# A change to a kernel

A Trainium2 kernel in Tile. Each change is traced through the code before it is run; then its result is given, and at the end why.

## The inputs

From the reference program:

~~~python
D_MODEL = 1024
BATCH = 1
SEQ = 512
DEPTH = 2
HEAD_DIM = 64
N_SB_HEADS = 4
N_MOBA_HEADS = 4
N_MLA_HEADS = 4
N_NSA_HEADS = 4
N_MEM_HEADS = 4
MEM_LEN = 256
BRANCH_W = 4 * HEAD_DIM
N_BRANCHES = 5
Q_BLOCK = 128
MOBA_BLOCK = 256
MOBA_TOPK = 3
MLA_Q_RANK = 256
MLA_KV_RANK = 128
MLA_NOPE = 64
MLA_ROPE = 32
MLA_V = 64
ROPE_THETA = 10000.0
NSA_CMP_LEN = 32
NSA_CMP_STRIDE = 16
NSA_SEL_LEN = 64
NSA_TOPN = 16
NSA_WINDOW = 512
NSA_PHI_HIDDEN = 128
N_GROUPS = 4
EXPERTS_PER_GROUP = 4
N_EXPERTS = N_GROUPS * EXPERTS_PER_GROUP
D_EXPERT = 256
TOPK_IN_GROUP = 2
DEEPNORM_ALPHA = (2.0 * DEPTH) ** 0.25
DEEPNORM_BETA = (8.0 * DEPTH) ** -0.25
LN_EPS = 1e-5
RMS_EPS = 1e-6
NEG = -1e30
BIG = 1e30
IN_TOTAL = sum(IN_SIZES)
IN_SPLITS = tuple(int(c) for c in np.cumsum(IN_SIZES)[:-1])
kernel_name = 'hybrid_gated_sparse_mixers_hmoe'
~~~

The reference program's inputs, by name, type and shape:

~~~text
x: float32 [1, 512, 1024]
mem: float32 [1, 256, 1024]
w_in: float32 [2, 1024, 2860]
g_cq: float32 [2, 256]
g_ckv: float32 [2, 128]
w_uq: float32 [2, 256, 384]
w_ukv: float32 [2, 128, 512]
nsa_pe: float32 [2, 32, 64]
w_phi_k1: float32 [2, 2048, 128]
w_phi_k2: float32 [2, 128, 64]
w_phi_v1: float32 [2, 2048, 128]
w_phi_v2: float32 [2, 128, 64]
w_mem_kv: float32 [2, 1024, 512]
w_br: float32 [2, 5, 256, 1024]
w_gate: float32 [2, 5, 1024, 1024]
b_gate: float32 [2, 5, 1024]
w_out: float32 [2, 1024, 1024]
ln1_g: float32 [2, 1024]
ln1_b: float32 [2, 1024]
w_rg: float32 [2, 1024, 4]
b_rg: float32 [2, 4]
w_re: float32 [2, 4, 1024, 4]
b_re: float32 [2, 4, 4]
w_up: float32 [2, 16, 1024, 512]
w_down: float32 [2, 16, 256, 1024]
ln2_g: float32 [2, 1024]
ln2_b: float32 [2, 1024]
~~~

## The kernel

This version passes the check below. Parts that the changes do not touch are left out, as marked.

~~~python
import math
from contextlib import ExitStack
import numpy as np
import concourse.bass as bass
import concourse.tile as tile
from concourse import mybir
F32 = mybir.dt.float32
F32R = mybir.dt.float32r
BF16 = mybir.dt.bfloat16
I32 = mybir.dt.int32
U32 = mybir.dt.uint32
AF = mybir.ActivationFunctionType
ALU = mybir.AluOpType
AX = mybir.AxisListType
P = 128
D = 1024
S = 512
NT = 4
KT = 8
DEPTH = 2
MEM = 256
ALPHA = (2.0 * DEPTH) ** 0.25
LN_EPS = 1e-5
RMS_EPS = 1e-6
NCMP = 31
BIGN = 1e33
CAP = 112
NE = 16
DE = 256
SLOPES = [2.0 ** (-2.0 * (h + 1)) for h in range(4)]
def host_constants():
    p = np.arange(P, dtype=np.float64)[:, None]
    u = np.arange(S, dtype=np.float64)[None, :]
    dist = p + 384.0 - u
    c = {}
    c["strip"] = np.where(dist >= 0, dist, BIGN).astype(np.float32)
    cs = np.full((P, NT, 32), BIGN, np.float32)
    n = np.arange(NCMP, dtype=np.float64)[None, :]
    for i in range(NT):
        d = 128 * i + p - (16 * n + 31)
        cs[:, i, :NCMP] = np.where(d >= 0, d, BIGN)
    c["cstrip"] = cs
    half = 16
    freqs = np.power(np.float32(10000.0), -np.arange(half, dtype=np.float32) / np.float32(half)).astype(np.float32)
    ang = np.arange(S, dtype=np.float32)[None, :] * freqs[:, None]
    cos, sin = np.cos(ang).astype(np.float32), np.sin(ang).astype(np.float32)
    r = np.concatenate([cos, cos, -sin, sin], 0)
    c["rope"] = np.concatenate([r, r], 0)
    m = np.zeros((P, 2, P), np.float32)
    m[:, 0] = np.eye(P)
    m[:, 1] = np.triu(np.ones((P, P)), 1)
    q = np.arange(P)
    c["mask"] = np.where(np.arange(P + 1)[None, :] <= q[:, None], 0.0, -1e30).astype(np.float32)
    c["mats"] = m
    v = np.zeros((P, 48), np.float32)
    v[:, 0] = q >= 31
    v[:, 32:48] = np.arange(16, 0, -1) / 64.0
    v[:, 8:24] = float(CAP) * np.arange(16)
    v[:, 24:28] = SLOPES
    c["vec"] = v
    c["iota"] = np.tile(np.arange(CAP, dtype=np.float32), (P, 1))
    return c
class Trunk:
    def __init__(self, tc, A, C, out, dbg=None, upto=None):
        self.tc, self.nc, self.A, self.C, self.out = tc, tc.nc, A, C, out
        self.dbg, self.upto = dbg or {}, upto
        self.uid = 0
    def nm(self, s):
        self.uid += 1
        return f"{s}_{self.uid}"
    def dump(self, name, ap):
        if name in self.dbg:
            self.nc.sync.dma_start(self.dbg[name], ap)
    def sb(self, pool, shape, tag, dt=F32):
        return pool.tile(shape, dt, tag=tag, name=self.nm(tag))
    def ps(self, tag, shape=(P, 512)):
        return self.pp[tag].tile(list(shape), F32, tag=tag, name=self.nm(tag))
    def hi(self, out, in_, scale=None, eng="act"):
        nc = self.nc
        if eng == "act":
            if scale is None:
                nc.scalar.copy(out, in_)
            elif isinstance(scale, float):
                nc.scalar.activation(out, in_, AF.Copy, scale=scale)
            else:
                nc.scalar.activation(out, in_, AF.Copy, scale=scale)
        else:
            if scale is None:
                nc.vector.tensor_copy(out, in_)
            else:
                nc.vector.tensor_scalar(out, in_, scale, None, ALU.mult)
    def lo(self, out, in_, hi, scale=None, eng="dve"):
        nc = self.nc
        e = nc.vector if eng == "dve" else nc.gpsimd
        if scale is None:
            e.tensor_tensor(out, in_, hi.bitcast(F32), ALU.subtract)
        else:
            e.scalar_tensor_tensor(out, in_, scale, hi.bitcast(F32), ALU.mult, ALU.subtract)
    def mm(self, out, lhsT, rhs, start, stop):
        self.nc.tensor.matmul(out, lhsT, rhs, start=start, stop=stop)
    def mm3(self, out, ah, al, bh, bl, start, stop):
        self.mm(out, ah, bh, start, False)
        self.mm(out, ah, bl, False, False)
        self.mm(out, al, bh, False, stop)
    def tr(self, out, in_, k=P):
        self.nc.tensor.transpose(out, in_, self.ident[:k, :k])
    def load_w(self, src, shape, tag="rw", pool=None):
        t = self.sb(pool or self.wp, [P, 1024 if tag == "rw" else 256], tag)
        n = 1
        for x in shape:
            n *= x
        v = t[:, :n]
        if len(shape) == 2:
            v = v.rearrange("p (a b) -> p a b", a=shape[0])
        if src is not None:
            self.nc.sync.dma_start(v, src)
        return v
    def split_w(self, raw, tag="wh", eng="dve", pool=None):
        a, b = raw.shape[1:]
        n = a * b if tag == "bh" else 1024
        t = self.sb(pool or self.wp, [P, 2, n], tag, F32R)
        h, l = (t[:, i, : a * b].rearrange("p (a b) -> p a b", a=a) for i in range(2))
        self.hi(h, raw)
        self.lo(l, raw, h, eng=eng)
        return h, l
    def cols(self, w, c0, n):
        return w[:, c0 : c0 + n].rearrange("(k p) c -> p k c", p=P)
    def fm_tile(self, wh, wl, M=P, N=S, x=None, cut=1):
        o = self.ps("f")
        xh, xl = (self.xh, self.xl) if x is None else x
        for c in range(cut):
            n = slice(c * N // cut, (c + 1) * N // cut)
            for k in range(KT):
                for m, (a, b) in enumerate(((wh, xh), (wh, xl), (wl, xh))):
                    self.nc.tensor.matmul(o[:M, n], a[:, k, :M], b[:, k, n], start=c + k + m == 0, stop=k == KT - 1 and m == 2,
                                          skip_group_check=cut > 1)
        return o
    def fm_chunk(self, w, c0, use, n=2, cut=1):
        for j in range(n):
            h, l = self.split_w(self.load_w(self.cols(w, c0 + j * P, P), (KT, P)))
            use(j, self.fm_tile(h, l, cut=cut))
            yield
    def tm_chunk(self, w, c0, use, x=None, nt=NT, outer="k"):
# ... lines 144 to 146 left out
        def part(g, kk, t):
            if g not in hl:
                hl[g] = self.split_w(self.load_w(w[512 * g : 512 * g + 512, c0 : c0 + 256].rearrange("(k p) c -> p k c", p=P), (4, 256)))
            h, l = hl[g]
            k = 4 * g + kk
            sl = slice(t * P, (t + 1) * P)
            d = o[t // 2][:, 256 * (t % 2) : 256 * (t % 2) + 256]
            for m, (a, b) in enumerate(((xh, h), (xh, l), (xl, h))):
                self.nc.tensor.matmul(d, a[:, k, sl], b[:, kk, :], start=k == 0 and m == 0 and t % 2 == 0,
                                      stop=k == KT - 1 and m == 2, skip_group_check=True)
        its = [(g, kk) for g in range(2) for kk in range(4)]
        if outer == "k":
# ... lines 159 to 161 left out
        for t in range(nt):
# ... lines 163 to 166 left out
            yield
    H2 = (slice(0, 64), slice(64, 128))
    def q_stack(self, ps, rows, scale):
        q = self.sb(self.ap, [P, S], "qk", F32R)
        other = self.H2[rows.start == 0]
        self.hi(q[rows, :], ps[rows, :S], scale)
        self.lo(q[other, :], ps[rows, :S], q[rows, :], scale)
        return q
    def k_pair(self, ps, n=S):
        kh = [self.sb(self.ap, [P, S], "qk", F32R) for _ in range(2)]
        kl = self.sb(self.ap, [P, S], "qk", F32R)
        for r, k in zip(self.H2, kh):
            other = self.H2[r.start == 0]
            self.hi(k[r, :n], ps[r, :n])
            self.hi(k[other, :n], ps[r, :n])
            self.lo(kl[r, :n], ps[r, :n], k[r, :n])
        return [(kh[0], kl, self.H2[0]), (kh[1], kl, self.H2[1])]
    def v_split(self, ps, nh=4):
        v = self.sb(self.ap, [P, nh, P], "v", F32R)
        src = ps[:, : nh * 64].rearrange("p (h d) -> p h d", d=64)
        self.hi(v[:, :, 0:64], src)
        self.lo(v[:, :, 64:128], src, v[:, :, 0:64])
        return v
    def score_block(self, i, L, passes, strip, slope=1.0, gate=None, causal=False):
        nc = self.nc
        s = self.ps("s")
        sl = slice(i * P, (i + 1) * P)
        n = len(passes)
        for j, (qq, kk) in enumerate(passes):
            self.mm(s[:, :L], qq(sl), kk(slice(0, L)), j == 0, j == n - 1)
        if causal:
            nc.vector.tensor_tensor(s[:, sl], s[:, sl], self.mask[:, :P], ALU.subtract)
        e = self.sb(self.ap, [P, 516], "ne")
        st = self.sb(self.ap, [P, 4], "st")
# ... lines 201 to 214 left out
    def to_pt(self, e, nb, dst):
        t = self.ps("pt")
        for b in range(nb):
            self.tr(t[:, b * P : (b + 1) * P], e[:, b * P : (b + 1) * P])
        src = t[:, : nb * P].rearrange("p (b q) -> p b q", q=P)
        h, l = dst
        self.hi(h, src)
        self.lo(l, src, h)
    def pv_out(self, pv, o32, at):
        tmp = self.sb(self.ap, [P, S], "ot")
        self.nc.scalar.copy(tmp[0:64, :], pv[64:128, :S])
        self.nc.vector.tensor_tensor(o32[at, :], pv[0:64, :S], tmp[0:64, :], ALU.add)
    def o_split(self, o32):
        o = self.sb(self.gp, [P, 2, S], "oh", F32R)
        h, l = o[:, 0, :], o[:, 1, :]
        self.hi(h, o32)
        self.lo(l, o32, h)
        return h, l
    def o_tile(self):
        return self.sb(self.gp, [P, S], "oo")
    def pt_tiles(self):
        h = self.sb(self.ap, [P, 13 * P], "pth", F32R)
        l = self.sb(self.ap, [P, 13 * P], "ptl", F32R)
        return h, l
    def causal_dst(self, pt, i, rev=False):
        out = []
        for t in pt:
            v = t.rearrange("p (c q) -> p c q", q=P)
            a = v[:, i : i + 3 * i + 1 : 3, :]
            out.append(a)
        return out
    def causal_pv(self, pv, pt, vt, start, stop):
        for j in range(NT):
            n = S - P * j
            c0 = (j + 3 * j) * P
            for m, t in enumerate(pt):
                self.mm(pv[:, P * j : S], vt(j), t[:, c0 : c0 + n], start and j == 0 and m == 0, stop and j == NT - 1 and m == 1)
    def causal_head(self, passes, vt, strip=0, slope=1.0):
        pt = self.pt_tiles()
        for i in range(NT):
            L = P * (i + 1)
            e = self.score_block(i, L, passes, self.strip[:, 384 - P * i : 512] if strip == 0 else None, slope, causal=strip == 1)
            self.to_pt(e, i + 1, self.causal_dst(pt, i))
        pv = self.ps("pv")
        self.causal_pv(pv, pt, vt, True, True)
        return pv
    def std_passes(self, q, k, qr=None):
        kh, kl, r = k
        return [(lambda sl: q[:, sl], lambda sl: kh[:, sl]), (lambda sl: q[r, sl], lambda sl: kl[r, sl])]
    def mem_kv(self, l):
        A = self.A
        self.mk, self.mv = [], []
        mt = [self.sb(self.ap, [P, 2, MEM], "qk", F32R) for _ in range(KT)]
        for t in range(2):
            raw = self.load_w(A["mem"][0, t * P : (t + 1) * P, :], (D,))
            for g in range(2):
                x = self.ps(("pt", "s")[t])
                for j in range(4):
                    k = 4 * g + j
                    self.tr(x[:, j * P : (j + 1) * P], raw[:, k * P : (k + 1) * P])
                for j in range(4):
                    h = mt[4 * g + j][:, 0, t * P : (t + 1) * P]
# ... lines 277 to 281 left out
        for _ in self.tm_chunk(w, 256, lambda t, ps: self.mv.append(self.v_split(ps)), x, 2):
# ... lines 283 to 289 left out
        def __init__(self, tiles):
            self.tiles = tiles
        def __getitem__(self, at):
            return self.tiles[at[1]][:, at[2]]
    def mem_q(self, l, cut=1):
        self.mq = []
        def use(j, ps):
            for r in self.H2:
                self.mq.append(self.q_stack(ps, r, -0.125))
        yield from self.fm_chunk(self.A["w_in"][l], 2604, use, cut=cut)
# ... lines 300 to 317 left out
    def sb_v(self, l, outer="k"):
        self.sv = []
        yield from self.tm_chunk(self.A["w_in"][l], 512, lambda t, ps: self.sv.append(self.v_split(ps)), outer=outer)
# ... lines 321 to 323 left out
        def useq(j, ps):
            for r in self.H2:
                self.sq.append(self.q_stack(ps, r, 0.125))
        def usek(j, ps):
            self.sk += self.k_pair(ps)
        for _ in self.fm_chunk(w, 0, useq):
            pass
        yield
        for _ in self.fm_chunk(w, 256, usek):
            pass
        yield
    def sb_att(self, l, out):
        nc = self.nc
        for pr in range(2):
            o32 = self.o_tile()
            out.append(o32)
            for hh in range(2):
# ... lines 341 to 343 left out
                for i in range(NT):
                    L = P * (i + 1)
# ... lines 346 to 366 left out
        def useq(j, ps):
            for r in self.H2:
                self.bq.append(self.q_stack(ps, r, -0.125 / SLOPES[len(self.bq)]))
        def usek(j, ps):
            self.bk += self.k_pair(ps)
        for _ in self.fm_chunk(w, 768, useq):
            pass
        yield
        for _ in self.fm_chunk(w, 1024, usek):
            pass
        yield
        for _ in self.tm_chunk(w, 1280, lambda t, ps: self.bv.append(self.v_split(ps))):
            pass
        yield
    def moba_att(self, l, out):
        for pr in range(2):
            o32 = self.o_tile()
            out.append(o32)
            for hh in range(2):
                h = 2 * pr + hh
                q, k = self.bq[h], self.bk[h]
                pv = self.causal_head(self.std_passes(q, k), lambda j: self.bv[j][:, h, :], 0, SLOPES[h])
                self.pv_out(pv, o32, self.H2[hh])
                yield
            self.dump(f"o_moba{pr}_{l}", o32)
    def mla_qkv(self, l):
        nc, A = self.nc, self.A
        w = A["w_in"][l]
        SC = -(96.0 ** -0.5)
# ... lines 396 to 418 left out
        u = self.sb(self.wp, [P, 2, 1024], "wh", F32R)
# ... lines 420 to 436 left out
        gp = self.ps("s")
# ... lines 438 to 445 left out
        def normed(c, js):
            rb = self.ps("s")
            for t in range(NT):
                self.tr(rb[:, t * P : (t + 1) * P], rk[:, c + 2 * t : c + 2 * t + 1].to_broadcast([P, P]))
            for j in js:
                x, g = cq[j], self.pcol[:, 40 + j : 41 + j]
                nc.vector.tensor_tensor(x, x, rb, ALU.mult)
                cc[j] = self.sb(self.ap, [P, 2, S], "cp", F32R)
                self.hi(cc[j][:, 0, :], x, g)
                self.lo(cc[j][:, 1, :], x, cc[j][:, 0, :], g)
# ... lines 456 to 511 left out
    def mla_att(self, l, out):
        for pr in range(2):
            o32 = self.o_tile()
            out.append(o32)
            for hh in range(2):
                h = 2 * pr + hh
                (qa, qb), (ka, kb) = self.lq[h], self.lk[h]
                K = slice(0, 96)
# ... lines 520 to 537 left out
        def tile_of(c0, c1):
            raw = self.load_w(None, (KT, P))
            nc.sync.dma_start(raw[:, :, 0:64], self.cols(w, 2208 + c0, 64))
            nc.sync.dma_start(raw[:, :, 64:128], self.cols(w, 2208 + c1, 64))
            return self.fm_tile(*self.split_w(raw))
# ... lines 543 to 614 left out
        def useq(j, ps):
            for r in self.H2:
                self.nq.append(self.q_stack(ps, r, -0.125 / SLOPES[len(self.nq)]))
        for _ in self.fm_chunk(w, 1952, useq):
# ... lines 619 to 697 left out
    def setup(self):
        nc, C = self.nc, self.C
        cp = self.cp
        def ld(name, shape, src=None, tag=None):
            t = cp.tile(shape, F32, tag=tag or name, name=tag or name)
            nc.sync.dma_start(t, C[name] if src is None else src)
            return t
        self.ident = ld("mats", [P, P], C["mats"][:, 0, :], "ident")
        self.zeros = cp.tile([P, 1], F32, tag="zeros", name="zeros")
        nc.vector.memset(self.zeros, 0.0)
        self.ones = cp.tile([P, 2], F32, tag="ones", name="ones")
        nc.vector.memset(self.ones, 1.0)
        self.mhalf = cp.tile([P, 16], F32, tag="mhalf", name="mhalf")
        nc.vector.memset(self.mhalf, -0.5)
        self.onesb = cp.tile([P, P], BF16, tag="onesb", name="onesb")
        nc.vector.memset(self.onesb, 1.0)
        self.trib = cp.tile([P, P], BF16, tag="trib", name="trib")
        self.gate = cp.tile([P, NT, 12], F32, tag="gate", name="gate")
        self.ld = ld
    def setup_rest(self):
        C, ld = self.C, self.ld
        self.mask = ld("mask", [P, P + 1])
        self.strip = ld("strip", [P, S])
        self.vec = ld("vec", [P, 48])
        self.prio = self.vec[:, 32:48]
        self.cstrip = ld("cstrip", [P, NT, 32])
        self.rope = ld("rope", [P, S])
        tri = self.sb(self.base, [P, P], "mg")
        self.nc.sync.dma_start(tri, C["mats"][:, 1, :])
        self.nc.vector.tensor_copy(self.trib, tri)
# ... lines 728 to 735 left out
        ps = self.ps("f")
# ... lines 737 to 741 left out
    def x_tile(self, src, t, tag="f"):
        for g in range(2):
            x = self.ps(tag)
            for j in range(4):
                self.tr(x[:, j * P : (j + 1) * P], src[:, (4 * g + j) * P : (4 * g + j + 1) * P])
            v = x.rearrange("p (k q) -> p k q", q=P)
            h = self.xh[:, 4 * g : 4 * g + 4, t * P : (t + 1) * P]
            self.hi(h, v)
            self.lo(self.xl[:, 4 * g : 4 * g + 4, t * P : (t + 1) * P], v, h)
    @staticmethod
    def weave(*parts):
        at = sorted(((j + 0.5 + 0.01 * i) / n, i) for i, (g, n) in enumerate(parts) for j in range(n))
        for _, i in at:
            next(parts[i][0], None)
        for g, _ in parts:
            for _ in g:
                pass
    def start(self, l):
        A = self.A
# ... lines 761 to 800 left out
    def new_x(self):
        self.xh = self.sb(self.base, [P, KT, S], "xh", F32R)
        self.xl = self.sb(self.base, [P, KT, S], "xl", F32R)
    def fill_rows(self, n, after):
        with self.tc.issue_after(after.ins):
            self.nc.gpsimd.dma_start(self.xd[n * CAP : (n + 1) * CAP, :].rearrange("p (a c) -> p a c", c=S),
                                     self.rope[:CAP].unsqueeze(1).to_broadcast([CAP, 2, S]))
    def norm(self, st, eps=LN_EPS):
        nc = self.nc
        mv = self.sb(self.rp, [P, 4], "mv")
        nc.vector.bn_aggr(mv[:, 0:2], st)
        nc.vector.tensor_scalar(mv[:, 1:2], mv[:, 1:2], eps, None, ALU.add)
        nc.gpsimd.tensor_tensor(mv[:, 2:3], mv[:, 1:2], self.mhalf[:, 0:1], ALU.pow)
        nc.vector.tensor_scalar(mv[:, 0:1], mv[:, 0:1], -1.0, None, ALU.mult)
        nc.vector.tensor_tensor(mv[:, 3:4], mv[:, 0:1], mv[:, 2:3], ALU.mult)
        return mv[:, 0:1], mv[:, 2:3], mv[:, 3:4]
    def affine(self, out, x, gb):
        self.nc.vector.tensor_tensor(out, x, gb[0], ALU.mult)
        self.nc.gpsimd.tensor_tensor(out, out, gb[1], ALU.add)
    def ln_params(self, which, l, pool, tag):
        t = self.sb(pool, [P, 2, D], tag)
        for j, n in enumerate(("g", "b")):
            self.nc.scalar.dma_start(t[:, j, :], self.A[f"ln{which}_{n}"][l].unsqueeze(0).to_broadcast([P, D]))
        return t[:, 0, :], t[:, 1, :]
    def w_out(self, l, h_dram):
# ... lines 826 to 829 left out
        pieces = [(p, k) for p in range(2) for k in range(KT)]
        wt = {}
        def weights(n):
            while len(wt) < min(n, len(pieces)):
                p, k = pieces[len(wt)]
                tag, pool = self.hl_slot()
                h, lw = self.split_w(self.load_w(w[k * P : (k + 1) * P, :], (1, D)), tag, "pool" if (p, k) in self.wo_pool else "dve", pool)
                wt[p, k] = h[:, 0, :], lw[:, 0, :]
# ... lines 838 to 845 left out
        with tc.tile_pool(name=f"hr{l}", bufs=1, reuse_waits="tile") as hrp:
            hrp = self.bufs(hrp)
            hrs, todo = {}, []
            def rows(t):
                hrs[t] = self.sb(hrp, [P, D], "hr")
                nc.scalar.dma_start(hrs[t], h_dram[t * P : (t + 1) * P, :])
            def tick(n=1):
                for x in list(todo):
                    x[0] -= n
                    while x[0] <= 0:
                        d = next(x[1], None)
                        if d is None:
                            todo.remove(x)
                            break
                        x[0] = d
            for p in range(2):
                ts = (2 * p, 2 * p + 1)
                o = {(t, half): self.ps("pv" if t % 2 and half else "f") for t in ts for half in range(2)}
                def mul(t, half, k):
                    c = slice(512 * half, 512 * half + 512)
                    sl = slice(t * P, (t + 1) * P)
                    self.mm3(o[t, half], mh[:, k, sl], ml[:, k, sl], wt[p, k][0][:, c], wt[p, k][1][:, c], k == 0, k == KT - 1)
                    tick()
# ... lines 869 to 880 left out
                for t in ts:
# ... lines 882 to 893 left out
                    if p == 0:
                        rows(t + 2)
            while todo:
                tick()
    def rows_done(self, t, o, hr, gb, pool):
# ... lines 899 to 902 left out
        for half in range(2):
            c = slice(512 * half, 512 * half + 512)
            nc.vector.scalar_tensor_tensor(hr[:, c], hr[:, c], ALPHA, o[half], ALU.mult, ALU.add)
            nc.vector.bn_stats(st[:, half, :], hr[:, c])
# ... lines 907 to 909 left out
        for half in range(2):
            self.logits(lp, xT[half], half)
        nmu, r, shift = self.norm(st)
        lg = self.lg[:, t, :]
        nc.vector.scalar_tensor_tensor(lg, self.rb[:, 1, :], nmu, lp[:, :20], ALU.mult, ALU.add)
        nc.vector.scalar_tensor_tensor(lg, lg, r, self.rb[:, 0, :], ALU.mult, ALU.add)
        nc.scalar.activation(hr, hr, AF.Identity, bias=shift, scale=r)
        for n in ((slice(0, D),) if t < NT - 1 else (slice(512, D), slice(0, 512))):
            e = nc.vector if n.stop == 512 else nc.gpsimd
            e.tensor_tensor(hr[:, n], hr[:, n], gb[0][:, n], ALU.mult)
# ... lines 920 to 922 left out
        if t == NT - 1:
            self.xT = self.sb(self.base, [P, 2, 2, KT, CAP], "xh", F32R)
            self.yb = self.sb(self.base, [P, 4, D], "xl")
            self.iota = self.yb[:, 1, 0:CAP]
            nc.scalar.dma_start(self.iota, self.C["iota"])
            self.xp, self.one = {}, self.yb[:, 0, : 2 * NT * CAP].rearrange("p (e t s) -> p e t s", e=2, t=NT)
            self.own_rows(0, range(NT - 1))
        self.places(t, mb)
# ... lines 931 to 933 left out
    def router_w(self, l, pool):
# ... lines 935 to 937 left out
        for g in range(4):
            nc.scalar.dma_start(raw[:, :, 4 + 4 * g : 8 + 4 * g], A["w_re"][l, g].rearrange("(k p) e -> p k e", p=P))
        rb = self.sb(pool, [P, 20], "h1T")
        nc.scalar.dma_start(rb[:, 0:4], A["b_rg"][l].unsqueeze(0).to_broadcast([P, 4]))
        nc.scalar.dma_start(rb[:, 4:20], A["b_re"][l].rearrange("g e -> (g e)").unsqueeze(0).to_broadcast([P, 16]))
        self.wr = self.sb(pool, [P, KT, 20], "wr")
        nc.vector.tensor_tensor(self.wr, raw, self.pcol[:, 43:51].unsqueeze(2).to_broadcast([P, KT, 20]), ALU.mult)
        o = self.ps("s")
        for k in range(KT):
            self.mm(o[:, :20], self.pcol[:, 51 + k : 52 + k].to_broadcast([P, P]), raw[:, k, :], k == 0, k == KT - 1)
        for k in range(KT):
            self.mm(o[:, 32:52], self.ones[:, 0:1].to_broadcast([P, P]), self.wr[:, k, :], k == 0, k == KT - 1)
        self.rb = self.sb(pool, [P, 2, 20], "rb")
        nc.vector.tensor_tensor(self.rb[:, 0, :], o[:, :20], rb, ALU.add)
        nc.vector.tensor_copy(self.rb[:, 1, :], o[:, 32:52])
    def logits_in(self, x, half, pool):
        xT = self.sb(pool, [P, 4, P], "h1T")
        ps = self.ps("s")
        for j in range(4):
            k = 4 * half + j
            self.tr(ps[:, j * P : (j + 1) * P], x[:, k * P : (k + 1) * P])
        self.nc.scalar.copy(xT, ps.rearrange("p (k q) -> p k q", q=P))
        return xT
    def logits(self, o, xT, half):
        for j in range(4):
            k = 4 * half + j
            self.mm(o[:, :20], xT[:, j, :], self.wr[:, k, :], k == 0, k == KT - 1)
    def route_start(self):
        rp = self.rp
        self.lg = self.sb(rp, [P, NT, 20], "lg")
        self.gm = self.sb(rp, [P, NT], "gm")
        self.ev = self.sb(rp, [P, NT, 2], "ev")
        self.M = self.sb(rp, [P, NT, 2, 16], "M")
        self.own = self.sb(rp, [P, NT, 16], "own")
        self.sidx = self.sb(rp, [P, NT, 2], "sidx", I32)
        self.cb = self.sb(rp, [P, NT + 1, 16], "cb", BF16)
        self.nc.vector.memset(self.cb[:, 0, :], 0.0)
        self.scat = []
    def first_max(self, v, mx):
        V = self.nc.vector
        k = self.sb(self.rp, [P, 5], "gk")
        V.tensor_reduce(mx, v, AX.X, ALU.max)
        V.scalar_tensor_tensor(k[:, 0:4], v, mx, self.prio[:, 12:], ALU.is_equal, ALU.mult)
        V.tensor_reduce(k[:, 4:5], k[:, 0:4], AX.X, ALU.max)
        return k
    def route(self, t, lg):
        rp, V = self.rp, self.nc.vector
# ... lines 985 to 988 left out
        V.tensor_tensor(el.rearrange("p (g e) -> p g e", g=4), lg[:, 4:20].rearrange("p (g e) -> p g e", g=4),
                        goh.unsqueeze(2).to_broadcast([P, 4, 4]), ALU.add)
        M, v, z = self.M[:, t], self.sb(rp, [P, 2, 8], "v8"), self.sb(rp, [P, 2, 16], "z")
        V.max(v[:, 0], el)
# ... lines 993 to 995 left out
        for c in range(2):
            V.tensor_scalar(M[:, c], z[:, 1], v[:, 1, c : c + 1], None, ALU.is_equal)
        V.tensor_copy(self.ev[:, t], v[:, 0, 0:2])
        mb = self.sb(rp, [P, 16], "mb", BF16)
# ... lines 1000 to 1002 left out
    def places(self, t, mb):
        nc, rp = self.nc, self.rp
        V = nc.vector
        M = self.M[:, t]
        rk = self.ps("pt")
        self.mm(rk[:, :16], self.onesb, self.cb[:, t, :], True, False)
        self.mm(rk[:, :16], self.trib, mb, False, True)
        slot, tmp = self.sb(rp, [P, 16], "slot"), self.sb(rp, [P, 2, 16], "rtmp")
        rank = tmp[:, 0]
        V.tensor_scalar(slot, rk[:, :16], float(self.cap), 65536.0, ALU.is_ge, ALU.mult)
        V.tensor_tensor(rank, rk[:, :16], self.vec[:, 8:24], ALU.add)
        V.tensor_tensor(slot, slot, rank, ALU.add)
        V.scalar_tensor_tensor(self.own[:, t], mb, -65536.0, slot, ALU.mult, ALU.add)
        si = self.sb(rp, [P, 2], "si")
        V.tensor_tensor(tmp, M, slot.unsqueeze(1).to_broadcast([P, 2, 16]), ALU.mult)
        V.tensor_reduce(si, tmp, AX.X, ALU.add)
        self.routed = V.tensor_copy(self.sidx[:, t, :], si)
        for c in range(2):
            i = nc.gpsimd.indirect_dma_start(
                out=self.xd[:, :], out_offset=bass.IndirectOffsetOnAxis(ap=self.sidx[:, t, c : c + 1], axis=0),
                in_=self.h1[:, t, :], in_offset=None, bounds_check=NE * CAP - 1, oob_is_err=False)
            for o in self.scat:
                self.tc.declare_no_dep(i.ins, o.ins, reason="rows of other tokens")
            self.scat.append(i)
    def route_rest(self):
        nc, rp = self.nc, self.rp
        V = nc.vector
        tot = self.ps("pt")
        self.mm(tot[:, :16], self.onesb, self.cb[:, NT, :], True, True)
        cnt = self.sb(rp, [P, 2], "cnt")
        V.tensor_reduce(cnt[:, 0:1], tot[:, :16], AX.X, ALU.max)
# ... lines 1034 to 1037 left out
        w = self.sb(rp, [P, 8, NT, 2], "rw")
        V.tensor_tensor(tmp, self.M, self.own.unsqueeze(2).to_broadcast([P, NT, 2, 16]), ALU.mult)
        V.tensor_reduce(w[:, 0], tmp, AX.X, ALU.add)
        V.tensor_tensor(tm2, self.M.rearrange("p t c e -> p (t c) e"), self.vec[:, 8:24].unsqueeze(1).to_broadcast([P, NT * 2, 16]), ALU.mult)
        V.tensor_reduce(w[:, 1], tm2, AX.X, ALU.add)
        V.tensor_scalar(w[:, 3], w[:, 0], 0.0, None, ALU.is_ge)
# ... lines 1044 to 1046 left out
        self.gidx = self.sb(rp, [P, NT, 2], "gidx", I32)
        V.tensor_scalar(w[:, 2], w[:, 2], float((NE - 1) * CAP - 1), None, ALU.min)
        V.tensor_copy(self.gidx, w[:, 2])
        eg = self.sb(rp, [P, NT, 4], "eg")
        V.tensor_tensor(eg, self.lg[:, :, 0:4], self.gm.unsqueeze(2).to_broadcast([P, NT, 4]), ALU.subtract)
        nc.scalar.activation(eg, eg, AF.Exp)
        V.tensor_reduce(w[:, 4, :, 0], eg, AX.X, ALU.add)
        e = w[:, 5]
        V.tensor_tensor(e, self.ev, self.ev[:, :, 0:1].to_broadcast([P, NT, 2]), ALU.subtract)
        nc.scalar.activation(e, e, AF.Exp)
        V.tensor_reduce(w[:, 4, :, 1], e, AX.X, ALU.add)
        V.tensor_tensor(w[:, 6, :, 0], w[:, 4, :, 0], w[:, 4, :, 1], ALU.mult)
        V.reciprocal(w[:, 6, :, 0], w[:, 6, :, 0])
        V.tensor_tensor(e, e, w[:, 6, :, 0:1].to_broadcast([P, NT, 2]), ALU.mult)
        wo = w[:, 7]
        self.wc = self.sb(rp, [P, NT, 2], "wc")
        V.tensor_scalar(e, e, 1.0 / ALPHA, None, ALU.mult)
        V.tensor_tensor(wo, e, w[:, 3], ALU.mult)
        V.tensor_tensor(self.wc, e, wo, ALU.subtract)
        V.tensor_tensor(w[:, 1], self.wc, self.M[:, :, :, NE - 1], ALU.mult)
        V.tensor_tensor(self.wc, self.wc, w[:, 1], ALU.subtract)
        self.we = self.sb(rp, [P, NT], "we")
        V.tensor_reduce(self.we, w[:, 1], AX.X, ALU.add)
        V.tensor_tensor(tmp, self.M, wo.unsqueeze(3).to_broadcast([P, NT, 2, 16]), ALU.mult)
        self.ow = self.sb(rp, [P, NT, 16], "ow")
        V.tensor_tensor(self.ow, tmp[:, :, 0], tmp[:, :, 1], ALU.add)
    def swiglu(self, ps, pool, tag, n=P):
        nc = self.nc
        t = self.sb(pool, [P, DE], tag)[:n]
        nc.scalar.activation(t, ps[:n, :DE], AF.Tanh, scale=0.5)
        nc.vector.scalar_tensor_tensor(t, t, 1.0, ps[:n, :DE], ALU.add, ALU.mult)
        nc.vector.tensor_tensor(t, t, ps[:n, DE : 2 * DE], ALU.mult)
        return t
    def past_capacity(self, l):
        nc, A = self.nc, self.A
        for t in range(NT):
            h1T = self.yb[:, 3, :].rearrange("p (k q) -> p k q", k=KT)
            w1 = self.yb[:, 1, :]
            for g in range(2):
                ps = self.ps("f")
                for j in range(4):
                    self.tr(ps[:, j * P : (j + 1) * P], self.h1[:, t, (4 * g + j) * P : (4 * g + j + 1) * P])
                nc.scalar.copy(h1T[:, 4 * g : 4 * g + 4, :], ps.rearrange("p (k q) -> p k q", q=P))
            for e in range(NE):
                up = self.ps("f")
                for j in range(4):
                    w = w1.rearrange("p (k f) -> p k f", k=2)
                    nc.sync.dma_start(w, A["w_up"][l, e, 256 * j : 256 * j + 256, :].rearrange("(k p) f -> p k f", p=P))
                    for k in range(2):
                        self.mm(up, h1T[:, 2 * j + k, :], w[:, k, :], j + k == 0, j + k == 4)
                hh = self.swiglu(up, self.gp, "gt")
                tp = self.ps("pv")
                for j in range(2):
                    self.tr(tp[:, j * P : (j + 1) * P], hh[:, j * P : (j + 1) * P])
                hT = self.sb(self.gp, [P, DE], "oo")
                nc.vector.tensor_scalar(hT, tp[:, :DE], 0.5, None, ALU.mult)
                y = [self.ps("pt"), self.ps("pt")]
                for j in range(2):
                    nc.sync.dma_start(w1, A["w_down"][l, e, P * j : P * j + P, :])
                    for half in range(2):
                        self.mm(y[half], hT[:, j * P : (j + 1) * P], w1[:, 512 * half : 512 * half + 512], j == 0, j == 1)
                for half in range(2):
                    c = slice(512 * half, 512 * half + 512)
                    nc.vector.scalar_tensor_tensor(self.h1[:, t, c], y[half], self.ow[:, t, e : e + 1], self.h1[:, t, c], ALU.mult, ALU.add)
    def load_pieces(self, l, n):
        nc, A = self.nc, self.A
        while len(self.pieces) < min(n, 6 * NE):
            e, j = divmod(len(self.pieces), 6)
            pool, tag = self.slots[self.slot % len(self.slots)]
            self.slot += 1
            while tag == "re" and len(self.pieces) >= self.re_end:
                pool, tag = self.slots[self.slot % len(self.slots)]
                self.slot += 1
            t = self.sb(pool, [P, 1024], tag)
            if j < 4:
                v = t.rearrange("p (k f) -> p k f", k=2)
                nc.sync.dma_start(v, A["w_up"][l, e, 256 * j : 256 * j + 256, :].rearrange("(k p) f -> p k f", p=P))
            else:
                v = t.rearrange("p (k f) -> p k f", k=1)
                nc.sync.dma_start(v, A["w_down"][l, e, P * (j - 4) : P * (j - 3), :].rearrange("(k p) f -> p k f", p=P))
            self.pieces.append(v)
    def hl_slot(self):
        self.nhi += 1
        return ("wh", self.wp) if (self.nhi - 1) % (self.nwh + self.neh) < self.nwh else ("eh", self.pre)
    def expert_split(self, n):
        if n not in self.hl:
            tag, pool = self.hl_slot()
            self.hl[n] = self.split_w(self.pieces[n], tag, "pool" if (n % 6 in self.pool_lo if n >= self.npre else n in self.pre_pool) else "dve", pool)
        return self.hl.pop(n) if n not in range(self.npre) else self.hl[n]
    def own_rows(self, e, ts):
        if 0 in ts:
            self.xp[e] = [self.ps(("s", "f")[e]) for _ in range(2)]
        for t in ts:
            one = self.one[:, e, t]
            self.nc.vector.tensor_scalar(one, self.iota, self.own[:, t, e : e + 1], 65536.0 - CAP * e, ALU.subtract, ALU.is_equal)
            for g in range(2):
                for j in range(4):
                    k = 4 * g + j
                    self.nc.tensor.matmul(self.xp[e][g][:, j * CAP : (j + 1) * CAP], self.h1[:, t, k * P : (k + 1) * P], one,
                                          start=t == 0 and j == 0, stop=t == NT - 1, skip_group_check=True)
    def rows_in(self, e, q):
        return q.dma_start(self.yb[:CAP, 2 + e % 2, :], self.xd[e * CAP : (e + 1) * CAP, :])
    def expert_x(self, e):
        xh, xl = self.xT[:, e % 2, 0], self.xT[:, e % 2, 1]
        for g in range(2):
            if e in self.xp:
                x = self.xp[e][g]
            else:
                x = self.ps("s")
                for j in range(4):
                    k = 4 * g + j
                    self.tr(x[:, j * CAP : (j + 1) * CAP], self.yb[:CAP, 2 + e % 2, k * P : (k + 1) * P], CAP)
            v = x[:, : 4 * CAP].rearrange("p (k q) -> p k q", q=CAP)
            self.hi(xh[:, 4 * g : 4 * g + 4, :], v)
            self.lo(xl[:, 4 * g : 4 * g + 4, :], v, xh[:, 4 * g : 4 * g + 4, :])
    def expert_up(self, l, e, j):
        if j == 0:
            self.up[e] = self.ps("f")
        xh, xl = self.xT[:, e % 2, 0], self.xT[:, e % 2, 1]
        self.load_pieces(l, 6 * e + j + 1)
        h, lw = self.expert_split(6 * e + j)
        up = self.up[e][:CAP]
        for kk in range(2):
            k = 2 * j + kk
            self.mm(up, xh[:, k, :], h[:, kk, :], k == 0, False)
            self.mm(up, xh[:, k, :], lw[:, kk, :], False, False)
            self.mm(up, xl[:, k, :], h[:, kk, :], False, k == KT - 1)
    def expert_down(self, l, e, j, hT, y):
        self.load_pieces(l, 6 * e + 5 + j)
        h, lw = self.expert_split(6 * e + 4 + j)
        js = slice(j * CAP, (j + 1) * CAP)
        for half in range(2):
            c = slice(512 * half, 512 * half + 512)
            self.mm(y[half], hT[:, 0, js], h[:, 0, c], j == 0, False)
            self.mm(y[half], hT[:, 0, js], lw[:, 0, c], False, False)
            self.mm(y[half], hT[:, 1, js], h[:, 0, c], False, j == 1)
    def experts(self, l):
        nc = self.nc
        self.up = {}
        self.rows_in(3, nc.sync)
        for j in range(4):
            self.expert_up(l, 0, j)
            if j == 1:
                self.own_rows(1, range(NT))
                self.expert_x(1)
        for e in range(NE - 1):
            self.expert_step(l, e)
    def expert_step(self, l, e):
        nc = self.nc
        more = e + 1 < NE
        hh = self.swiglu(self.up[e], *((self.ep, "sw") if more else (self.gp, "gt")), CAP)
        if more:
            self.expert_up(l, e + 1, 0)
        tp = self.ps("pv")
        for j in range(2):
            self.tr(tp[:, j * CAP : (j + 1) * CAP], hh[:, j * P : (j + 1) * P], CAP)
        hT = self.sb(self.ep, [P, 2, 2 * CAP], "hT", F32R) if more else self.sb(self.gp, [P, 2, 2 * CAP], "bh", F32R)
        self.hi(hT[:, 0, :], tp[:, : 2 * CAP], 0.5)
        self.lo(hT[:, 1, :], tp[:, : 2 * CAP], hT[:, 0, :], 0.5)
        if more:
            self.expert_up(l, e + 1, 1)
        if e + 2 < NE:
            self.expert_x(e + 2)
            if e + 4 < NE:
                self.rows_in(e + 4, self.xq)
        y = [self.ps("pt")[:CAP], self.ps("pt")[:CAP]]
        for j in range(2):
            self.expert_down(l, e, j, hT, y)
        yo = self.yb[:, e % 2, :] if more else self.sb(self.gp, [P, D], "oh")
        for half in range(2):
            c = slice(512 * half, 512 * half + 512)
            if more or half == 0:
                nc.scalar.copy(yo[:CAP, c], y[half])
            else:
                nc.vector.tensor_copy(yo[:CAP, c], y[half])
        if more:
            self.yq.dma_start(self.yd[e * CAP : (e + 1) * CAP, :], yo[:CAP])
            for j in (2, 3):
                self.expert_up(l, e + 1, j)
        else:
            self.y = yo
    def last_expert(self, l):
        nc = self.nc
        e = NE - 1
        one = self.sb(self.pre, [P, D], "rp")
        iota, one = one[:, NT * CAP : (NT + 1) * CAP], one[:, : NT * CAP]
        nc.sync.dma_start(iota, self.C["iota"])
        for t in range(NT):
            o = one[:, t * CAP : (t + 1) * CAP]
            nc.vector.tensor_scalar(o, iota, self.own[:, t, e : e + 1], 65536.0 - CAP * e, ALU.subtract, ALU.is_equal)
            nc.vector.tensor_scalar(o, o, self.we[:, t : t + 1], None, ALU.mult)
        ys = []
        for t in range(NT):
            ys.append([self.sb(self.pre, [P, D], "rp") for _ in range(2)])
            for c in range(2):
                nc.gpsimd.indirect_dma_start(
                    out=ys[t][c], out_offset=None, in_=self.yd[:, :],
                    in_offset=bass.IndirectOffsetOnAxis(ap=self.gidx[:, t, c : c + 1], axis=0),
                    bounds_check=e * CAP - 1, oob_is_err=False)
        self.expert_step(l, e)
        n = nc.values_load(self.cnt[0:1, 0:1], min_val=0, max_val=S)
        with self.tc.If(n > self.cap):
            self.past_capacity(l)
        ps = self.ps("s")
        for t in range(NT):
            self.tr(ps[:CAP, t * P : (t + 1) * P], one[:, t * CAP : (t + 1) * CAP])
        self.oneT = self.sb(self.gp, [P, S], "oo")
        nc.scalar.copy(self.oneT[:CAP], ps[:CAP])
        for t in range(NT):
            for half in range(2):
                c = slice(512 * half, 512 * half + 512)
                x, y = self.h1[:, t, c], [y[:, c] for y in ys[t]]
                if t in self.cmb_pool:
                    nc.scalar.activation(y[0], y[0], AF.Copy, scale=self.wc[:, t, 0:1])
                    nc.gpsimd.tensor_tensor(x, x, y[0], ALU.add)
                else:
                    nc.vector.scalar_tensor_tensor(x, y[0], self.wc[:, t, 0:1], x, ALU.mult, ALU.add)
                nc.vector.scalar_tensor_tensor(x, y[1], self.wc[:, t, 1:2], x, ALU.mult, ALU.add)
    def combine(self, l):
        nc = self.nc
        gb = []
        for n in ("g", "b"):
            for half, tag in enumerate(("mt", "mt") if n == "g" else ("mt", "krh")):
                t = self.sb(self.ap, [P, 512], tag)
                nc.scalar.dma_start(t, self.A[f"ln2_{n}"][l, 512 * half : 512 * half + 512].unsqueeze(0).to_broadcast([P, 512]))
                gb.append(t)
        last = l == DEPTH - 1
        if not last:
            self.new_x()
            self.layer_cols(l + 1)
        def parts(t):
            h = self.h1[:, t, :]
            st = self.sb(self.rp, [P, 2, 6], "bst")
            halves = [h[:, 512 * i : 512 * i + 512] for i in range(2)]
            for i, x in enumerate(halves):
                o = self.ps("pt")
                self.mm(o, self.oneT[:CAP, t * P : (t + 1) * P], self.y[:CAP, 512 * i : 512 * i + 512], True, True)
                nc.vector.tensor_tensor(x, x, o, ALU.add)
                nc.vector.bn_stats(st[:, i, :], x)
            _, r, shift = self.norm(st, LN_EPS / ALPHA ** 2)
            for i, x in enumerate(halves):
                nc.scalar.activation(x, x, AF.Identity, bias=shift, scale=r)
                for j in range(2):
                    (nc.gpsimd if (i, j) in self.cmb_gb else nc.vector).tensor_tensor(x, x, gb[2 * j + i], (ALU.mult, ALU.add)[j])
                if last:
                    nc.sync.dma_start(self.out[0, t * P : (t + 1) * P, 512 * i : 512 * i + 512], x)
            yield
            if not last:
                nc.sync.dma_start(self.hd[t * P : (t + 1) * P, :], h)
                if "h2" in self.dbg:
                    nc.sync.dma_start(self.dbg["h2"][t * P : (t + 1) * P, :], h)
                self.x_tile(h, t, "s")
            yield
        return [parts(t) for t in range(NT)]
    def open_gat(self, n):
        st = ExitStack()
        self.gp = self.bufs(st.enter_context(self.tc.tile_pool(name=f"gat{n}", bufs=1, reuse_waits="tile", side="right")))
        return st
    def layer(self, l, gat):
        nc, tc = self.nc, self.tc
        with tc.tile_pool(name=f"att{l}", bufs=1, reuse_waits="tile") as ap:
            self.ap = self.bufs(ap)
            self.start(l)
            last = self.mixer(l)
        for _ in self.gates(l, *last, False):
            pass
        gat.close()
        with tc.tile_pool(name=f"pre{l}", bufs=1, reuse_waits="tile") as pre:
            pre = self.bufs(pre)
            self.nhi, self.slot, self.pieces = 0, 0, []
            nrp, nre = self.BUFS["rp"], self.BUFS["re"]
            self.pre = pre
            self.slots = [(pre, "rp")] * nrp + [(self.wp, "rw")] * self.nrw
            self.w_out(l, self.A["x"][0] if l == 0 else self.hd)
            with tc.tile_pool(name=f"exp{l}", bufs=1, reuse_waits="tile") as ep:
                self.ep = self.bufs(ep)
                self.slots += [(self.ep, "re")] * nre
                self.load_pieces(l, nrp + self.nrw + self.nfirst)
                i = self.rows_in(2, nc.sync)
                with tc.issue_after(i.ins):
                    self.load_pieces(l, len(self.slots))
                self.hl = {}
                with tc.issue_after(self.routed.ins):
                    self.route_rest()
                    for j in range(self.npre):
                        self.expert_split(j)
                self.experts(l)
            gat = self.open_gat(l + 1)
            self.last_expert(l)
        return gat
    BUFS = dict(rb=2, bh=2, gt=2, oo=4, oh=2, qk=14, v=6, ne=3, st=6, ot=2, mt=3, cp=2, uw=3,
                wo=5, hr=3, h1T=2, mv=2, s1=2, bst=2, sw=2, hT=2, rp=18, re=4, eh=2, rtmp=2, rbig=2, y=8)
    nrw, nwh = 3, 3
    nfirst, npre = 0, 5
    pre_pool = ()
    re_end = 94
    gap, order = (3, 2, 8), "m01mm021v3v2v3v"
    cmb_pool, cmb_gb = (2, 3), ((1, 1),)
    wo_pool = ((1, 1), (1, 3), (1, 5))
    neh = BUFS["eh"]
    pool_lo = (2,)
    qs = "pp"
    class _Pool:
        def __init__(self, pool, bufs):
            self.pool, self.bufs = pool, bufs
        def tile(self, shape, dt, tag, name):
            return self.pool.tile(shape, dt, tag=tag, name=name, bufs=self.bufs.get(tag, 1))
    def bufs(self, pool):
        return self._Pool(pool, self.BUFS)
    def run(self):
        tc, nc = self.tc, self.nc
        self.cap = getattr(self, "cap", CAP)
        with ExitStack() as ctx:
            self.cp = ctx.enter_context(tc.tile_pool(name="const", bufs=1))
            self.wp = self._Pool(ctx.enter_context(tc.tile_pool(name="wts", bufs=1)), dict(rw=self.nrw, wh=self.nwh))
            self.rp = self.bufs(ctx.enter_context(tc.tile_pool(name="route", bufs=1)))
            self.base = self._Pool(ctx.enter_context(tc.tile_pool(name="base", bufs=1)), {})
            dp = ctx.enter_context(tc.tile_pool(name="rows", bufs=1, space=bass.MemoryType.DRAM))
            self.xd = dp.tile([NE * CAP, D], F32, tag="xd", name="xd")
            self.yd = dp.tile([(NE - 1) * CAP, D], F32, tag="yd", name="yd")
            self.hd = dp.tile([S, D], F32, tag="hd", name="hd")
            self.pp = {}
            for tag, n in (("f", 3), ("s", 2), ("pt", 2), ("pv", 1)):
                self.pp[tag] = ctx.enter_context(tc.tile_pool(name=f"ps_{tag}", bufs=n, space=bass.MemoryType.PSUM))
            self.xq = {'s': nc.sync, 'a': nc.scalar, 'p': nc.gpsimd}[self.qs[0]]
            self.yq = {'s': nc.sync, 'a': nc.scalar, 'p': nc.gpsimd}[self.qs[1]]
            self.setup()
            gat = self.open_gat(0)
# ... lines 1375 to 1378 left out
            with tc.tile_pool(name="tail", bufs=1, reuse_waits="tile") as ap:
# ... lines 1380 to 1383 left out
_INS = ["x", "mem", "w_in", "g_cq", "g_ckv", "w_uq", "w_ukv", "nsa_pe", "w_phi_k1", "w_phi_k2", "w_phi_v1", "w_phi_v2",
        "w_mem_kv", "w_br", "w_gate", "b_gate", "w_out", "ln1_g", "ln1_b", "w_rg", "b_rg", "w_re", "b_re", "w_up", "w_down",
        "ln2_g", "ln2_b"]
def kernel(**inputs):
# ... lines 1388 to 1393 left out
    arrays, A, C = {}, {}, {}
    for name in _INS:
        a = _np.ascontiguousarray(inputs[name])
        arrays[f"in_{name}_dram"] = a
        A[name] = nc.dram_tensor(f"in_{name}_dram", a.shape, _mybir.dt.from_np(a.dtype), kind="ExternalInput").ap()
    for name, a in host_constants().items():
        arrays[f"const_{name}_dram"] = a
        C[name] = nc.dram_tensor(f"const_{name}_dram", a.shape, _mybir.dt.from_np(a.dtype), kind="ExternalInput").ap()
    out = nc.dram_tensor("out_0_dram", (1, S, D), _mybir.dt.float32, kind="ExternalOutput").ap()
# ... lines 1403 to 1407 left out
~~~

## The check

Each version is built for the chip and then run in the instruction-level simulator with its race detector on. The run must end, and the outputs must be finite and agree with the reference within bounds. A version can fail by a data race, a semaphore race, a deadlock, NaN or inf, wrong values, a read of memory that it has not written, or a refusal by the build. The simulator fills memory that was never written with NaN and refuses most reads of bytes that still belong to an earlier tile. Tile gives a tile its slot at its first write; tiles of one tag take their slots in the order in which the code first writes them, while other ready work may be reordered; a deadlock over slots is found when the kernel is built.

## Change 1, to the kernel above

~~~diff
--- before.py
+++ after.py
@@ -57,6 +57,7 @@
     v[:, 32:48] = np.arange(16, 0, -1) / 64.0
     v[:, 8:24] = float(CAP) * np.arange(16)
     v[:, 24:28] = SLOPES
+    v[:, 28] = q
     c["vec"] = v
     c["iota"] = np.tile(np.arange(CAP, dtype=np.float32), (P, 1))
     return c
@@ -1114,9 +1115,6 @@
             e, j = divmod(len(self.pieces), 6)
             pool, tag = self.slots[self.slot % len(self.slots)]
             self.slot += 1
-            while tag == "re" and len(self.pieces) >= self.re_end:
-                pool, tag = self.slots[self.slot % len(self.slots)]
-                self.slot += 1
             t = self.sb(pool, [P, 1024], tag)
             if j < 4:
                 v = t.rearrange("p (k f) -> p k f", k=2)
@@ -1190,6 +1188,9 @@
                 self.own_rows(1, range(NT))
                 self.expert_x(1)
         for e in range(NE - 1):
+            if e == self.ys_at:
+                self.ys = [[self.sb(self.pre, [P, D], "rp") for _ in range(2)] for _ in range(NT)]
+                self.slot += 2 * NT
             self.expert_step(l, e)
     def expert_step(self, l, e):
         nc = self.nc
@@ -1212,46 +1213,37 @@
         y = [self.ps("pt")[:CAP], self.ps("pt")[:CAP]]
         for j in range(2):
             self.expert_down(l, e, j, hT, y)
-        yo = self.yb[:, e % 2, :] if more else self.sb(self.gp, [P, D], "oh")
-        for half in range(2):
-            c = slice(512 * half, 512 * half + 512)
-            if more or half == 0:
-                nc.scalar.copy(yo[:CAP, c], y[half])
-            else:
-                nc.vector.tensor_copy(yo[:CAP, c], y[half])
         if more:
-            self.yq.dma_start(self.yd[e * CAP : (e + 1) * CAP, :], yo[:CAP])
+            yo = self.yb[:CAP, e % 2, :]
+            for half in range(2):
+                nc.scalar.copy(yo[:, 512 * half : 512 * half + 512], y[half])
+            self.yq.dma_start(self.yd[e * CAP : (e + 1) * CAP, :], yo)
             for j in (2, 3):
                 self.expert_up(l, e + 1, j)
         else:
-            self.y = yo
+            self.y = [self.sb(self.gp, [P, D], "oh", F32R)[:CAP] for _ in range(2)]
+            for half in range(2):
+                c = slice(512 * half, 512 * half + 512)
+                self.hi(self.y[0][:, c], y[half])
+                self.lo(self.y[1][:, c], y[half], self.y[0][:, c])
     def last_expert(self, l):
         nc = self.nc
-        e = NE - 1
-        one = self.sb(self.pre, [P, D], "rp")
-        iota, one = one[:, NT * CAP : (NT + 1) * CAP], one[:, : NT * CAP]
-        nc.sync.dma_start(iota, self.C["iota"])
+        e, ys = NE - 1, self.ys
         for t in range(NT):
-            o = one[:, t * CAP : (t + 1) * CAP]
-            nc.vector.tensor_scalar(o, iota, self.own[:, t, e : e + 1], 65536.0 - CAP * e, ALU.subtract, ALU.is_equal)
-            nc.vector.tensor_scalar(o, o, self.we[:, t : t + 1], None, ALU.mult)
-        ys = []
-        for t in range(NT):
-            ys.append([self.sb(self.pre, [P, D], "rp") for _ in range(2)])
             for c in range(2):
                 nc.gpsimd.indirect_dma_start(
                     out=ys[t][c], out_offset=None, in_=self.yd[:, :],
                     in_offset=bass.IndirectOffsetOnAxis(ap=self.gidx[:, t, c : c + 1], axis=0),
                     bounds_check=e * CAP - 1, oob_is_err=False)
+        ps = self.ps("s")
+        for t in range(NT):
+            self.mm(ps[:CAP, t * P : (t + 1) * P], self.own[:, t, e : e + 1].to_broadcast([P, CAP]), self.ident, True, True)
+        self.oneT = self.sb(self.gp, [P, S], "oo", F32R)[:CAP]
+        nc.vector.tensor_scalar(self.oneT, ps[:CAP], self.vec[:CAP, 28:29], CAP * e - 65536.0, ALU.subtract, ALU.is_equal)
         self.expert_step(l, e)
         n = nc.values_load(self.cnt[0:1, 0:1], min_val=0, max_val=S)
         with self.tc.If(n > self.cap):
             self.past_capacity(l)
-        ps = self.ps("s")
-        for t in range(NT):
-            self.tr(ps[:CAP, t * P : (t + 1) * P], one[:, t * CAP : (t + 1) * CAP])
-        self.oneT = self.sb(self.gp, [P, S], "oo")
-        nc.scalar.copy(self.oneT[:CAP], ps[:CAP])
         for t in range(NT):
             for half in range(2):
                 c = slice(512 * half, 512 * half + 512)
@@ -1280,8 +1272,9 @@
             halves = [h[:, 512 * i : 512 * i + 512] for i in range(2)]
             for i, x in enumerate(halves):
                 o = self.ps("pt")
-                self.mm(o, self.oneT[:CAP, t * P : (t + 1) * P], self.y[:CAP, 512 * i : 512 * i + 512], True, True)
-                nc.vector.tensor_tensor(x, x, o, ALU.add)
+                for j in range(2):
+                    self.mm(o, self.oneT[:, t * P : (t + 1) * P], self.y[j][:, 512 * i : 512 * i + 512], j == 0, j == 1)
+                nc.vector.scalar_tensor_tensor(x, o, self.we[:, t : t + 1], x, ALU.mult, ALU.add)
                 nc.vector.bn_stats(st[:, i, :], x)
             _, r, shift = self.norm(st, LN_EPS / ALPHA ** 2)
             for i, x in enumerate(halves):
@@ -1339,7 +1332,7 @@
     nrw, nwh = 3, 3
     nfirst, npre = 0, 5
     pre_pool = ()
-    re_end = 94
+    ys_at = 13
     gap, order = (3, 2, 8), "m01mm021v3v2v3v"
     cmb_pool, cmb_gb = (2, 3), ((1, 1),)
     wo_pool = ((1, 1), (1, 3), (1, 5))
~~~

### Trace

1. The hunks in order.
- `v[:, 28] = q`: column 28 of `vec` holds the partition index.
- `load_pieces`: the `re_end` skip loop goes; a piece takes `self.slots[self.slot % len(self.slots)]` without exception.
- `experts`: at `e == 13` eight "rp" tiles `self.ys` are created and `self.slot` moves by 8.
- `expert_step`: the last expert writes two F32R "oh" tiles (hi, lo) in place of one F32 tile.
- `last_expert`: the "rp" tile `one` goes; gathers write `self.ys`; four matmuls into an "s" tile and one `tensor_scalar` build `oneT` ("oo", F32R) ahead of `expert_step` and the `If`.
- `combine`: two accumulating matmuls into "pt"; `we` is applied in a `scalar_tensor_tensor`.
- `re_end = 94` becomes `ys_at = 13`.

2. Piece-to-tag map. `self.slots` is 18 "rp", 3 "rw", then 4 "re": 25 entries, with indices 0-17 rp, 18-20 rw, 21-24 re. `w_out` is partly left out, so whether it loads pieces early is unseen; from the printed lines piece n takes index n % 25. `expert_step(e)` calls `expert_up(e+1, 0)` and `(e+1, 1)`, `expert_down(e, ..)`, then `expert_up(e+1, 2)` and `(e+1, 3)`, which loads up to 6(e+1)+4 pieces. After step 12 that is 82 pieces, and `self.slot` is 82. The jump makes it 90. Pieces 82-95 take slots 90-103, indices 15-24 and 0-3:
- 82, 83, 84: rp. 85, 86, 87: rw. 88, 89, 90, 91: re. 92-95: rp.

3. Can a piece land in "re" after the `exp` pool closes, which the removed loop prevented? Step 14 ends with `expert_up(15, 3)`, 94 pieces loaded. `last_expert` runs outside `exp` and loads 94 and 95 in `expert_down`: indices 2 and 3, both rp. Pieces 88-91 are split in step 14 (90 in `expert_up(15,0)`, 91, then 88 and 89 in `expert_down(14)`), all inside the pool. The closed pool is not touched.

4. "rp" slots, 18 of them. `self.ys` is created at e = 13, but a slot comes at the first write, the gather in `last_expert`. Do the eight gathers and the pieces wait on each other? In write order: pieces 75-81, 82-84, 92, 93, the eight `ys`, then 94, 95. At the gathers every piece up to 93 has a split traced earlier, and those splits need no gather. The eight `ys` live until the final loop of `last_expert`; pieces 94 and 95 need two more, ten of 18. Counting round-robin, 94 and 95 follow tiles 18 writes back, pieces from the range 59-66 and 75-81, long split. The gathers wait on the `yd` stores of steps 0-14, which need nothing from `last_expert`. No cycle forms.

5. "oh" slots, `oh=2` in the new `gat` pool. `self.y` holds two tiles of [P, 1024] at 4 bytes, 4 KiB each, the size of `o_split`'s [P, 2, S]. Written in order y[0], y[1]; both are read in `combine`. The next "oh" user is `o_split` of the next layer, reached through `gates` and `mixer`, which are left out; it waits for the eight matmul pairs of `combine`. Those need `oneT`, `self.y` and a "pt" slot only. The old code held one "oh" tile over the same span, the new one holds both, which delays `o_split` and closes no loop in the printed lines. The tag's size and count are unchanged.

6. "oo" slots across the `If`, `oo=4`. `oneT` now lives while `past_capacity` cycles `hT` tiles of tag "oo". One slot is held, three rotate; each `hT` is written by DVE and read by four matmuls before the next. A slot is the first free one from the pool, so three suffice. If slots were handed out strictly in turn, the fourth `hT` would meet `oneT`, whose readers follow the block; `pool.tile` draws from the free pool at first write, and the Trainium skill does not say more. This stays the largest residual risk.

7. The new matmuls. `lhsT` is `own[:, t, 15:16]` broadcast to [128, 112], fp32 in SBUF; `rhs` is `ident` [128, 128]. The output is [112, 128] with `out[s, p] = own[p, t, 15]`. `router_w` feeds a column broadcast as `lhsT` in the same form, and K = 128, M = 112 fit the array. Four groups share one bank, each with start and stop. The Trainium skill, "PSUM — Partial Sum Buffer", states that a first matmul clears the bits and not the data, so columns 0-127 survive the start at columns 128-255; nothing accumulates. All of `ps[:112, 0:512]` is written before the DVE read. `own` is written for every t in `places`. The "s" slots are free: `expert_x(15)` ran in step 13.

8. Values of `oneT`. `own = slot - 65536*mb`. For a token routed to expert 15 with rank r < 112, `own = r + 1680 - 65536`. The test is `(own - s) == 1680 - 65536`, true at s = r. An unrouted token has `own >= 1680`, and an overflowed one has `own = r + 1680`; neither can match a negative target. The magnitudes stay below 2^17 and each product is with 1.0 or 0.0, so the fp32 matmul carries these integers through. Column 28 overlaps neither 8:24, 24:28 nor 32:48, and `ld("vec", [P, 48])` loads it. The pointer scalar `vec[:CAP, 28:29]` starts at partition 0 like the input; one tensor input is in PSUM. 0.0 and 1.0 are exact in F32R, and a DVE instruction with an F32R output is what `lo` issues.

9. `combine`. Both operands are F32R with K = 112 partitions, all written: `hi` and `lo` cover both halves of `self.y[j][:112]`. `o = oneT^T (hi + lo)` selects the row of y at near fp32 precision. Then `x = o * we + x`, with `we[:, t]` per token partition, equal to the old product of one-hot and `we`. For an overflowed token of expert 15, `oneT` has a zero column and `we` is zero since `wc = e - wo`; for others `o` is a sum of zeros times finite rows. Unused rows of `xd` come from `fill_rows`, unchanged. ACT and DVE both read each "pt" bank, and `lo` depends on `hi` through `self.y[0]`, which orders them.

10. Removed work. The `iota` DMA and two DVE ops per t leave with their tile; `we` is still written in `route_rest` before `combine`. The Pool gathers read `gidx` and `yd` under tracked tiles.

11. Weighing. No certain fault appears. The riskiest new access is a piece load after `exp` closes, closed by `self.slot += 2 * NT`, which sends pieces 94 and 95 to "rp". Possible but unproven are a slot deadlock over "oo" or "rp" and a builder check on the grouped matmuls. The forecast is a pass.

Verdict before the run: it passes the check (chance of passing: 66 in 100).

### Result

The version deadlocked.

~~~text
DeadlockException: Deadlock detected!
Tile oo_1509_7790 (needed by I-7757, BassTileConditionalBlock from kernel.py::1245) is waiting for a slot of tag 'oo' of pool 'gat1' (bufs=4); only 1 of that tag's slots is held (by oo_1492_7701), but this control-flow block can't start until as many are free as its body uses.
Tile bh_2136_11167 (needed by I-11168, InstTensorCopy from kernel.py::83) is waiting for a slot of tag 'bh' of pool 'gat1' (bufs=2); all of that tag's slots are held by bh_2091_10924, bh_2129_11122.
Tile rb_2181_11413 (needed by I-11414, InstDMACopy from kernel.py::117) is waiting for a slot of tag 'rb' of pool 'gat1' (bufs=2); all of that tag's slots are held by rb_2135_11165, rb_2162_11290.
Tile wh_1942_10116 (needed by I-10117, InstTensorCopy from kernel.py::83) is waiting for a slot of tag 'wh' of pool 'wts' (bufs=3); all of that tag's slots are held by wh_1930_10013, wh_1932_10042, wh_1936_10077.
Tile rw_1959_10225 (needed by I-10226, InstDMACopy from kernel.py::117) is waiting for a slot of tag 'rw' of pool 'wts' (bufs=3); all of that tag's slots are held by rw_1914_9908, rw_1941_10114, rw_1957_10208.
If the tiles on a line above must be live at the same time, raise bufs= for their tag or give some of them another tag.
  line 1396, in kernel: with _tile.TileContext(nc) as tc:
~~~

## Trying a fix

The first line names the fault: block I-7757 needs `oo` slots of `gat1` (bufs=4), one is held by oo_1492_7701, and the block starts only when as many are free as its body uses. The only printed `oo` tile written between `open_gat` and the `If` is `oneT`; change 1 moved it there, and `combine` reads it after the block. The body, `past_capacity`, writes NT * NE = 64 `hT` tiles of tag `oo`, so it asks for all four while three can be free. Step 6 wrongly let three suffice. The bh, rb, wh and rw lines are likely followers. A repair must keep the body off any slot held across it. Retagging `hT` as `gt` leaves `oneT` early and adds no buffer; the body already takes both `gt` slots through `swiglu`.

~~~diff
--- before.py
+++ after.py
@@ -1100,5 +1100,5 @@
                 for j in range(2):
                     self.tr(tp[:, j * P : (j + 1) * P], hh[:, j * P : (j + 1) * P])
-                hT = self.sb(self.gp, [P, DE], "oo")
+                hT = self.sb(self.gp, [P, DE], "gt")
                 nc.vector.tensor_scalar(hT, tp[:, :DE], 0.5, None, ALU.mult)
                 y = [self.ps("pt"), self.ps("pt")]
~~~

The block no longer uses `oo`, so `oneT` may stay live. It needs both `gt` slots; the last expert's `gt` tile is freed by its transposes before. Inside, `hh` and `hT` alternate: each `hh` ends at its transposes, each `hT` at four matmuls, so two slots suffice. `hT` has the [P, DE] shape of `hh`, so space stays. The two `oh` tiles lie outside the body. The remaining risk is a slot wait in the next layer that this deadlock hid. Chance of passing: 83 in 100.

The patched version passed the check.

The pass confirms the cause: with `hT` off "oo", `oneT` stays ahead of the `If` and the build gets through; nothing was run on a chip. It does not show whether the block's body was entered. The patch cures the fault for the check and keeps all of change 1. It gives up buffering: `hh` and `hT` now share two "gt" slots. Writing `oneT` after the block would also free the slot.

## Why change 1 failed

The deciding rule comes from the message: a control-flow block cannot start until as many slots of a tag are free as its body uses. Waiting cannot free `oneT`: its readers in `combine` write "pt" tiles that follow the block's own in write order, and those tiles are freed by instructions that read `h1` after the block has written it. Before the change `oneT` was first written after the `If`.

On a chip. The build stops while the instructions are being ordered, so no program exists and nothing reaches a chip.

The trace in hindsight. Step 6 found the right place and closed it wrongly: "One slot is held, three rotate" and "so three suffice". It treated the body of the `If` as straight-line code that takes its slots one at a time. It never asked what the block needs free at entry, although an `If` body is scheduled as one unit. The step called this the largest residual risk, yet step 11 ranked the piece loads first. Step 11's "No certain fault appears" and its forecast of a pass fall with step 6; the patched version passed with that one tag changed.

Step 4 names one range too many. In round-robin order, the tiles 18 writes before pieces 94 and 95 are pieces 77 and 78, inside its range 75-81; none comes from 59-66. Its conclusion stands. Step 11 credits `self.slot += 2 * NT` with closing the risk of a piece load after `exp` closes. By the map of step 2, without that jump pieces 94 and 95 would take indices 19 and 20, which are "rw" slots of the pool `wts`, and that pool outlives `exp` too. The slot indices in steps 2 and 3 recount correctly.

To carry over. When a tile is written before a control-flow block such as `tc.If` and read after it, list the pool tags that the body allocates. Where all the body's tiles of a tag are allocated inside it, the block needs as many slots of that tag free at entry as its body uses, so a tile of the same tag that is held across the block can deadlock the build when too few slots remain.
